# A change to a kernel

A Trainium2 kernel in Tile. Each change is traced through the code before it is run; then its result is given, and at the end why.

## The inputs

From the reference program:

~~~python
D_MODEL = 1024
BATCH = 1
SEQ = 256
DEPTH = 2
CHUNK = 64
N_MIXERS = 2
N_ATTN_LAYERS = (DEPTH + 1) // 2
N_REC_LAYERS = DEPTH // 2
N_HEADS = 16
HEAD_DIM = D_MODEL // N_HEADS
LEFT_CHUNKS = 8
BAND_CHUNKS = LEFT_CHUNKS + 1
BAND = BAND_CHUNKS * CHUNK
MAX_REL_DIST = 128
N_REL = 2 * MAX_REL_DIST + 1
NEG_INF = -1e30
D_RNN = D_MODEL
N_RG_BLOCKS = 8
RG_BLOCK = D_RNN // N_RG_BLOCKS
CONV_WIDTH = 4
RG_C = 8.0
D_FF = 4 * D_MODEL
RMS_EPS = 1e-6
DEPTH_2 = 1
HEAD_DIM_2 = 64
ATTN_WIDTH = D_MODEL // 2
N_ATTN_HEADS = ATTN_WIDTH // HEAD_DIM_2
N_KV_HEADS = 2
KV_WIDTH = N_KV_HEADS * HEAD_DIM_2
WINDOW = 128
BLOCK = 128
ROPE_THETA = 500000.0
ROTARY_DIM = HEAD_DIM_2 // 4
POOL_WINDOWS = (2, 4, 8, 16)
N_POOL_GROUPS = len(POOL_WINDOWS)
POOL_WIDTH = D_MODEL // 2
POOL_GROUP_WIDTH = POOL_WIDTH // N_POOL_GROUPS
MIX_WIDTH = ATTN_WIDTH + POOL_WIDTH
IN_WIDTH = ATTN_WIDTH + 2 * KV_WIDTH + POOL_WIDTH
D_FF_2 = 2816
EPS = 1e-6
_drawn_inputs = setup_inputs
def setup_inputs(seed=0):
    out = dict(first_inputs(seed))
    for name, value in second_inputs(seed + 1).items():
        if name != "x":
            out[name + "_2"] = value
    return out
def setup_inputs(seed=0):
    import zlib
    import numpy as np
    out = dict(_drawn_inputs(seed))
    spreads = {}
    factors = {'rec_b_ga': 28.226,
     'rec_b_gx': 8.0,
     'rec_b_o': 4.418,
     'sink_logits_2': 30.501,
     'ffn2_norm_2': 3.067}
    for name, (base, spread) in spreads.items():
        noise = np.random.default_rng([zlib.crc32(name.encode()), seed]).standard_normal(out[name].shape)
        drawn = base * np.exp(spread * noise) if base else spread * noise
        out[name] = jnp.asarray(drawn.astype(out[name].dtype))
    for name, factor in factors.items():
        out[name] = (out[name] * factor).astype(out[name].dtype)
    return out
~~~

## The kernel

This version passes the check below. Parts that the changes do not touch are left out, as marked.

~~~python
from collections import deque
from contextlib import ExitStack, contextmanager, nullcontext
import concourse.bass as bass
import concourse.tile as tile
from concourse import mybir
from concourse._compat import with_exitstack
from concourse.masks import make_identity
F32 = mybir.dt.float32
F32R = mybir.dt.float32r
AF = mybir.ActivationFunctionType
ALU = mybir.AluOpType
P = 128
T = 256
D = 1024
KD = D // P
EPS = 1e-6
NEG = -1e30
MOST = 3.0e38
NFF = 32
NFF2 = 22
URGENT = 1000
WHOLE = slice(0, 512)
HALVES = slice(0, 256), slice(256, 512)
AHEAD = 3
AFTER = ((3, 4), (4, 6))
TAIL = 5
T_N = (5, 6)
PARKED = {4: 0, 8: 1, 12: 2, 20: 3}
C_BIN, C_CW, C_CB, C_BGA, C_BGX, C_AP, C_PS = 0, 16, 48, 56, 64, 72, 80
N_COL = 84
R_MIX0, R_MLP0, R_MIX1, R_MLP1, R_FIN, R_FFN1, R_MIX2, R_FFN2, R_FIN2, R_BO = range(10)
def flat(ap):
    return ap.rearrange("p t n -> p (t n)")
def blk(x, n):
    return x[:, n * T : (n + 1) * T]
def run(gen):
    for _ in gen:
        pass
def weave(gen, n, side, late=0):
    done = 0
    for i, _ in enumerate(gen):
        upto = min(len(side), max(i + 1 - late, 0) * len(side) // n)
        while done < upto:
            side[done]()
            done += 1
    for f in side[done:]:
        f()
def rest():
    pass
class Core:
    def __init__(self, ctx, tc, a):
        self.tc = tc
        self.nc = nc = tc.nc
        self.a = a
        def pool(name, bufs, **kw):
            return ctx.enter_context(tc.tile_pool(name=name, bufs=bufs, **kw))
        self.const = pool("const", 1)
        self.raw = pool("raw", 4)
# ... lines 59 to 67 left out
        self.ps = pool("ps", 8, space=bass.MemoryType.PSUM)
        self.ident = self.const.tile([P, P], F32, name="ident")
        make_identity(nc, self.ident)
        self.mhalf = self.const.tile([P, 1], F32, name="mhalf")
        nc.vector.memset(self.mhalf, -0.5)
        self.h = [self.const.tile([P, D], F32, name=f"h{t}") for t in range(2)]
        self.plan, self.at, self.loaded, self.fetched = [], {}, 0, 0
        self.high, self.low, self.held, self.hold = {}, {}, deque(), False
        self.side, self.step = deque(), 0
        self.primed, self.home, self.limit, self.gate = [], {}, None, None
    def psum(self, name):
        return self.ps.tile([P, 512], F32, tag="ps", name=name)
    def slot(self, name):
        return self.big.tile([P, 2048], F32, tag="big", name=name)
    def split(self, hi, lo, src):
        high = self.nc.scalar.activation(hi, src, AF.Copy).ins
        return high, self.rest(lo, src, hi)
    def rest(self, lo, src, hi):
        return self.nc.vector.tensor_tensor(
            out=lo, in0=src, in1=hi.bitcast(F32), op=ALU.subtract
        ).ins
    def planned(self, name, src, n=1024):
        for i in range(src.shape[0]):
            self.at[name, i] = len(self.plan)
            self.plan.append((name, i, src[i], n))
    def load(self, upto):
        while self.loaded < min(len(self.plan), upto, self.limit or upto):
            nm, j, src, n = self.plan[self.loaded]
            if (nm, j) in self.high:
                self.loaded += 1
                continue
            self.fetch(self.loaded + 1)
            raw = self.home.pop((nm, j))
            hi = self.wh.tile([P, 1024], F32R, tag="wh", name=f"wh_{nm}_{j}")
            self.nc.scalar.activation(hi[:, :n], raw[:, :n], AF.Copy)
            self.high[nm, j] = hi
            self.held.append((nm, j, n, raw, hi))
            if not self.hold:
                self.lows()
            self.loaded += 1
    def park(self, name, i):
        src = self.plan[self.at[name, i]][2]
        raw = self.raw.tile([P, 1024], F32, tag="raw", name=f"raw_{name}_{i}")
        self.fed = self.nc.sync.dma_start(raw, src).ins
        both = self.big.tile([P, 2048], F32R, tag="big", name=f"wp_{name}_{i}")
        hi, lo = both[:, :1024], both[:, 1024:]
        self.split(hi, lo, raw)
        self.high[name, i], self.low[name, i] = hi, lo
    def fetch(self, upto):
        for i in range(max(self.loaded, self.fetched), upto):
            nm, j, src, n = self.plan[i]
            raw = self.raw.tile([P, 1024], F32, tag="raw", name=f"raw_{nm}_{j}")
            self.fed = self.nc.sync.dma_start(raw[:, :n], src).ins
            self.home[nm, j] = raw
            self.fetched = i + 1
    def lows(self, n=None):
        while self.held and n != 0:
            n = n and n - 1
            nm, j, n, raw, hi = self.held.popleft()
            lo = self.wl.tile([P, 1024], F32R, tag="wl", name=f"wl_{nm}_{j}")
            self.rest(lo[:, :n], raw[:, :n], hi[:, :n])
            self.low[nm, j] = lo
    def weights(self, name, i, low=False):
        self.load(self.at[name, i] + (1 if self.hold else 1 + AHEAD))
        if low and (name, i) not in self.low:
            self.lows()
        return (self.low if low else self.high)[name, i]
    def approach(self, name, i):
        self.end = self.at[name, i] + 1
        while self.end < len(self.plan) and self.plan[self.end][:2] in self.high:
            self.end += 1
        self.fetch(self.end + 2)
        with self.tc.issue_after(self.gate) if self.gate is not None else nullcontext():
            self.load(self.end + 2)
        self.hold, self.gate = True, None
    def nearer(self, n):
        with self.tc.issue_after(self.squared):
            self.load(self.end + n)
    def release(self):
        if self.hold:
            self.hold = False
            with self.behind():
                self.lows()
    @contextmanager
    def behind(self):
        with self.tc.issue_after(self.turned[0]), self.tc.issue_after(self.turned[1]):
            yield
    def urgent(self):
        return self.tc.high_priority(offset=URGENT)
    def first(self, f):
        with self.urgent():
            f()
    def prime(self, func, after=None):
        o = self.sm.tile([P, 1], F32, tag="prime", name=f"prime_{len(self.primed)}")
        self.primed.append(func)
        with self.tc.issue_after(after) if after is not None else nullcontext():
            self.nc.scalar.activation(o, self.mhalf, func)
    def gain(self, row, name):
        t = self.gb.tile([P, D], F32, tag="gb", name=name)
        with self.tc.issue_after(self.fed):
            self.nc.sync.dma_start(t, self.a["rows"][row : row + 1, :].to_broadcast([P, D]))
        return [t[:, n * 512 : (n + 1) * 512] for n in range(2)]
    def spread(self, row, name):
        nc = self.nc
        one = self.const.tile([1, P], F32, name="one")
        nc.vector.memset(one, 1.0)
        t = self.gb.tile([P, D], F32, tag="gb", name=f"row_{name}")
        nc.sync.dma_start(t[0:1, :], self.a["rows"][row : row + 1, :])
        out = []
        for n in range(2):
            out.append(self.psum(f"{name}_{n}"))
            nc.tensor.matmul(out[n], one, t[0:1, n * 512 : (n + 1) * 512], start=True, stop=True)
        return out
    def b_gen(self, xt, blocks, evac, fill=0, mid=(), late=(3, 4), whole=None):
        nc = self.nc
        def high(ps, chunk, fb, j, t=None):
            hi = self.weights(chunk[0], 2 * chunk[1] + j).rearrange("p (k n) -> p k n", n=256)
            for kk in range(4):
                k = 4 * j + kk
                if t is None:
                    o, x = ps, xt[:, k].rearrange("p t s n -> p (t s n)")
                else:
                    o, x = ps[:, t * T : (t + 1) * T], xt[:, k, t].rearrange("p s n -> p (s n)")
                nc.tensor.matmul(
                    o, hi[:, kk, fb * P : (fb + 1) * P], x, start=k == 0 and t != 1, stop=False
                )
        def low(ps, chunk, fb, j):
            lo = self.weights(chunk[0], 2 * chunk[1] + j, True).rearrange("p (k n) -> p k n", n=256)
            o = ps.rearrange("p (t s n) -> p t s n", t=2, s=2)[:, :, 0, :]
            for kk in range(4):
                k = 4 * j + kk
                nc.tensor.matmul(
                    o, lo[:, kk, fb * P : (fb + 1) * P], xt[:, k, :, 0, :], start=False, stop=k == KD - 1
                )
        def summed(ps, chunk, fb, j):
            hi, lo = (
                self.weights(chunk[0], 2 * chunk[1] + j, low).rearrange("p (k n) -> p k n", n=256)
                for low in (False, True)
            )
            for kk in range(4):
                k = 4 * j + kk
                for w, part in ((hi, 0), (hi, 1), (lo, 0)):
                    nc.tensor.matmul(
                        ps, w[:, kk, fb * P : (fb + 1) * P], xt[:, k, :, part, :],
                        start=k == 0 and w is hi and not part, stop=k == KD - 1 and w is lo,
                    )
        def done(chunk, fb, ps):
            evac(chunk[0], chunk[2] + fb, ps.rearrange("p (t s n) -> p t s n", t=2, s=2))
        mid = list(mid)
        first = [(c, fb) for c in blocks[:fill] for fb in range(2)]
        acc = []
        for i, (c, fb) in enumerate(first):
# ... lines 220 to 233 left out
        for i, ((c, fb), ps) in enumerate(zip(first, acc)):
# ... lines 235 to 266 left out
    def join(self, out, ps, name, bias=None, scale=1.0):
        nc = self.nc
        tb = self.tmp.tile([P, 2, P], F32, tag="tb", name=f"tb_{name}")
        if bias is None:
            nc.scalar.activation(tb, ps[:, :, 1, :], AF.Copy, scale=scale)
        else:
            nc.scalar.activation(tb, ps[:, :, 1, :], AF.Identity, bias=bias)
        if scale == 1.0:
            nc.vector.tensor_tensor(out=out, in0=ps[:, :, 0, :], in1=tb, op=ALU.add)
        else:
            nc.vector.scalar_tensor_tensor(
                out=out, in0=ps[:, :, 0, :], scalar=scale, in1=tb, op0=ALU.mult, op1=ALU.add
            )
    def stationary(self, name, src):
        parts = {}
        def chunk(i):
            if i not in parts:
                hl = [
                    self.lhs.tile([P, 512], F32R, tag=f"l{s}", name=f"l{s}_{name}_{i}") for s in range(2)
                ]
                with self.urgent():
                    self.split(hl[0], hl[1], src(i))
                parts[i] = hl
            return parts[i]
        def lhs(k, t, s):
            return chunk(k // 2)[s][:, (k % 2) * T + t * P : (k % 2) * T + (t + 1) * P]
        return lhs
    def a_gen(self, name, nk, lhs, evac, head=0, mid=(), tail=4, hook=(), late=0, half=False):
        nc = self.nc
        acc = {}
        def bank(t, n):
            if (t, n) not in acc:
                acc[t, n] = self.psum(f"a_{name}_{t}{n}")
            return acc[t, n]
        def high(k, t, n, part):
            w = self.weights(name, k)[:, n * 512 : (n + 1) * 512]
            nc.tensor.matmul(bank(t, n), lhs(k, t, part), w, start=k == 0 and not part, stop=False)
        def low(k, t, n):
            w = self.weights(name, k, True)[:, n * 512 : (n + 1) * 512]
            nc.tensor.matmul(bank(t, n), lhs(k, t, 0), w, start=False, stop=k == nk - 1)
        def mm(k, t, n):
            high(k, t, n, 0)
            high(k, t, n, 1)
            low(k, t, n)
        mid, hook = list(mid), list(hook)
        for t in range(2 if head else 0):
            for k in range(head):
                for part in range(2):
                    for n in range(2):
                        high(k, t, n, part)
                for n in range(2 if k else 0):
                    low(k - 1, t, n)
                if t == 0 and k >= head - 2 and mid:
                    mid.pop(0)()
                yield
            for n in range(2):
                low(head - 1, t, n)
        for f in mid:
            f()
        for k in range(head, nk - tail):
            for t in range(2):
                for n in range(2):
                    mm(k, t, n)
                yield
        normed = bool(hook)
        if normed:
            self.approach(name, nk - 1)
        for t in range(2):
            for n in range(2):
                for i, k in enumerate(range(nk - tail, nk)):
                    mm(k, t, n)
                    if t == 1 and n == 1 and i >= late and hook:
                        hook.pop(0)()
                        if not hook:
                            with self.urgent(), self.behind():
                                evac(1, 0, bank(1, 0), WHOLE)
                    if k == nk - 1 and not (hook and t and not n):
                        with self.urgent():
                            for cc in HALVES if half and t and n else (WHOLE,):
                                evac(t, n, bank(t, n)[:, cc], cc)
                        if normed:
                            self.nearer(AFTER[t][n])
                    yield
    def later(self, delay, f):
        self.side.append((self.step + delay, f))
    def stepped(self, gen):
        for _ in gen:
            self.step += 1
            while self.side and self.side[0][0] <= self.step:
                self.side.popleft()[1]()
            yield
    def flush(self):
        while self.side:
            self.side.popleft()[1]()
class Norm:
    def __init__(self, c, row, name, scale=None, spread=False):
        self.c, self.name, self.scale = c, name, scale
        self.g = (c.spread if spread else c.gain)(row, f"g_{name}")
        self.sums, self.hn = {}, {}
        self.x = None
    def evac(self, t, n, ps, cc=WHOLE):
        c, nc = self.c, self.c.nc
        h = self.part(c.h[t], n, cc)
        if self.scale is None:
            nc.vector.tensor_tensor(out=h, in0=ps, in1=h, op=ALU.add)
        else:
            nc.vector.scalar_tensor_tensor(
                out=h, in0=ps, scalar=self.scale, in1=h, op0=ALU.mult, op1=ALU.add
            )
        self.stat(t, n, cc)
        if n == 1 and cc.stop == 512:
            self.finish(t)
    def part(self, x, n, cc=WHOLE):
        return x[:, n * 512 + cc.start : n * 512 + cc.stop]
    def token(self, t):
        if t not in self.hn:
            self.hn[t] = self.c.tok.tile([P, D], F32, tag="hn", name=f"hn_{self.name}{t}")
        return self.hn[t]
    def stat(self, t, n, cc=WHOLE):
        self.square(t, self.part(self.c.h[t], n, cc), self.part(self.token(t), n, cc))
    def square(self, t, x, junk, i=0):
        c = self.c
        parts = self.sums.setdefault((t, i), [])
        ss = c.sm.tile([P, 1], F32, tag=f"ss{i}", name=f"ss{i}_{self.name}{t}_{len(parts)}", bufs=6)
        c.squared = c.nc.scalar.activation(
            junk, x, AF.Square, scale=1.0 / 32.0, accum_out=ss
        ).ins
        parts.append(ss)
    def sum(self, t, i=0, least=EPS):
        c = self.c
        parts = self.sums.pop((t, i))
        v = c.sm.tile([P, 1], F32, tag=f"v{i}", name=f"v{i}_{self.name}{t}")
        c.nc.vector.scalar_tensor_tensor(
            out=v, in0=parts[0], scalar=least, in1=parts[1], op0=ALU.add, op1=ALU.add
        )
        for ss in parts[2:]:
            c.nc.vector.tensor_tensor(out=v, in0=v, in1=ss, op=ALU.add)
        return v
    def power(self, v, name):
        r = self.c.sm.tile([P, 1], F32, tag="r", name=f"r_{name}")
        self.c.nc.gpsimd.tensor_tensor(out=r, in0=v, in1=self.c.mhalf, op=ALU.pow)
        return r
    def finish(self, t):
        r = self.power(self.sum(t), f"{self.name}{t}")
        for n in range(2):
            self.c.nc.vector.scalar_tensor_tensor(
                out=self.part(self.hn[t], n), in0=self.part(self.c.h[t], n), scalar=r, in1=self.g[n],
                op0=ALU.mult, op1=ALU.mult,
            )
    def turned(self, t):
        def half(n):
            c = self.c
            if self.x is None:
                self.x = c.xt.tile([P, KD, 2, 2, P], F32R, tag="xt", name=f"xt_{self.name}")
            ps = c.psum(f"tr_{self.name}{t}_{n}")
            for i in range(4):
                c.nc.tensor.transpose(
                    ps[:, i * P : (i + 1) * P], self.hn[t][:, n * 512 + i * P : n * 512 + (i + 1) * P],
                    c.ident,
                )
            k = slice(4 * n, 4 * n + 4)
            with c.urgent():
                c.turned = c.split(
                    self.x[:, k, t, 0, :], self.x[:, k, t, 1, :], ps.rearrange("p (k n) -> p k n", n=P)
                )
        return [lambda: half(0), lambda: half(1)]
class Norm2(Norm):
    def __init__(self, c, row, row2, name):
        super().__init__(c, row, name)
        self.g2 = c.gain(row2, f"g2_{name}")
        self.r = {}
    def evac(self, t, n, ps, cc=WHOLE):
        c, nc = self.c, self.c.nc
        h, hn = (self.part(x, n, cc) for x in (c.h[t], self.token(t)))
        nc.vector.tensor_tensor(out=hn, in0=ps, in1=h, op=ALU.add)
        nc.vector.tensor_tensor(out=h, in0=hn, in1=self.g[n][:, cc], op=ALU.mult)
        for i, src in enumerate((hn, h)):
            junk = c.tmp.tile([P, 512], F32, tag="s", name=f"junk{i}_{self.name}{t}{n}{cc.start}", bufs=4)
            self.square(t, src, junk[:, cc], i)
        if n == 1 and cc.stop == 512:
            self.finish(t)
    def finish(self, t):
        c, nc = self.c, self.c.nc
        v, u = self.sum(t), self.sum(t, 1, 0.0)
        w = c.sm.tile([P, 1], F32, tag="w", name=f"w_{self.name}{t}")
        nc.vector.scalar_tensor_tensor(out=w, in0=v, scalar=EPS, in1=u, op0=ALU.mult, op1=ALU.add)
        r12 = self.power(w, f"{self.name}{t}_2")
        self.r[t] = self.power(v, f"{self.name}{t}")
        for n in range(2):
            nc.vector.scalar_tensor_tensor(
                out=self.part(self.hn[t], n), in0=self.part(c.h[t], n), scalar=r12, in1=self.g2[n],
                op0=ALU.mult, op1=ALU.mult,
            )
    def turned(self, t):
        first, second = super().turned(t)
        def after():
            second()
            with self.c.behind():
                for u in range(2):
                    self.c.nc.scalar.activation(self.c.h[u], self.c.h[u], AF.Copy, scale=self.r[u])
        return [first, after if t else second]
class Last(Norm):
    def __init__(self, c, row, name, out, scale):
        super().__init__(c, row, name, scale)
        self.out = out
    def stat(self, t, n, cc=WHOLE):
        c, nc = self.c, self.c.nc
        h = self.part(c.h[t], n, cc)
        junk = c.tmp.tile([P, 512], F32, tag="s", name=f"junk_{self.name}{t}{n}{cc.start}", bufs=4)
        if t and n and cc.start:
            parts = self.sums[t, 0]
            ss = c.sm.tile([P, 1], F32, tag="ss0", name=f"ss0_{self.name}_last", bufs=6)
# ... lines 479 to 487 left out
    def gained(self, t, n):
        self.c.nc.vector.tensor_tensor(
            out=self.part(self.token(t), n), in0=self.part(self.c.h[t], n), in1=self.g[n], op=ALU.mult
        )
    def finish(self, t):
        nc = self.c.nc
        r = self.power(self.sum(t), f"{self.name}{t}")
        if t:
            self.gained(t, 1)
        for n in (1, 0):
            hn = self.part(self.hn[t], n)
            if n:
                nc.vector.tensor_scalar_mul(hn, hn, r)
            else:
                nc.scalar.activation(hn, hn, AF.Copy, scale=r)
            nc.sync.dma_start(self.out[0, t * P : (t + 1) * P, n * 512 : (n + 1) * 512], hn)
@with_exitstack
def forward(ctx: ExitStack, tc, a, out):
    nc = tc.nc
    c = Core(ctx, tc, a)
    ctx.enter_context(tc.manual_schedule(engines={mybir.EngineType.PE}))
    def fetch(t):
        for n in range(2):
            cc = slice(n * 512, (n + 1) * 512)
            nc.sync.dma_start(c.h[t][:, cc], a["x"][0, t * P : (t + 1) * P, cc])
    norm = Norm(c, R_MIX0, "mix0", spread=True)
    fetch(0)
    c.planned("v", a["w_v"])
    with c.urgent():
        for n in range(2):
            norm.stat(0, n)
        norm.finish(0)
    c.hold = True
    c.load(1)
    for i, f in enumerate(norm.turned(0)):
        f()
        with c.behind():
            if not i:
                c.lows()
            else:
                c.hold = False
            c.load(2 + i)
            if not i:
                fetch(1)
    with c.urgent(), c.behind():
        for n in range(2):
            norm.stat(1, n)
# ... lines 535 to 539 left out
    def mlp_plan(i):
        c.planned(f"m{i}", a["w_m1"][i])
        c.planned(f"n{i}", a["w_m2"][i])
    def ffn_plan(i):
        for j in range(NFF2 // 2):
            c.planned(f"g{i}_{j}", a[f"w_g{i}"][2 * j : 2 * j + 2])
            c.planned(f"u{i}_{j}", a[f"w_u{i}"][2 * j : 2 * j + 2])
        c.planned(f"d{i}", a[f"w_d{i}"])
# ... lines 548 to 552 left out
    for half in range(2):
        c.planned(f"i{half}", a["w_qkv2"][4 * half : 4 * half + 4], 768)
        c.planned(f"p{half}", a["w_pc"][2 * half : 2 * half + 2])
    c.planned("mo", a["w_mo"])
    ffn_plan(2)
    cols = c.const.tile([P, N_COL], F32, name="cols")
    norm = attention(c, norm, cols)
    norm = mlp(c, 0, norm, lambda: Norm(c, R_MIX1, "mix1"))
    norm = recurrent(c, norm, cols)
    norm = mlp(c, 1, norm, lambda: Norm2(c, R_FIN, R_FFN1, "ffn1"))
    norm = ffn(c, 1, norm, lambda: Norm(c, R_MIX2, "mix2", 0.5))
    norm = mixer(c, norm, cols)
    ffn(c, 2, norm, lambda: Last(c, R_FIN2, "fin2", out, 0.5))
def attention(c, norm, cols):
    nc, a = c.nc, c.a
    xt = norm.x
    vt = c.slot("vt")
    def evac_v(t, n, ps, cc):
        nc.scalar.activation(vt[:, t * D + n * 512 : t * D + (n + 1) * 512], ps, AF.Copy)
    run(c.a_gen(
        "v", KD, lambda k, t, s: xt[:, k, t, s, :], evac_v, head=5, mid=norm.turned(1), tail=3,
    ))
    qt, kt, ot = c.slot("qt"), c.slot("kt"), c.slot("ot")
    bias = [c.slot(f"bias{i}") for i in range(2)]
    for i in range(2):
        nc.sync.dma_start(bias[i], a["bias"][i])
        nc.gpsimd.memset(bias[i].rearrange("p (h u) -> p h u", u=T)[0:64, :, 192:256], NEG)
    def evac(name, f, ps):
        dst = blk(qt if name[0] == "q" else kt, f)
        with c.urgent():
            c.join(
                dst.rearrange("p (t n) -> p t n", n=P), ps, f"{name}_{f}",
                scale=0.125 if name[0] == "q" else 1.0,
            )
    state = {}
    def scores(f):
        ps = [c.psum(f"s_{f}_{e}") for e in range(2)]
        for t in (1, 0):
            for e in range(2):
                p0 = e * 64
                q, k = blk(qt, f)[p0 : p0 + 64, :], blk(kt, f)[p0 : p0 + 64, :]
                nc.tensor.matmul(
                    ps[e][:, t * 128 : t * 256 + 128], q[:, t * 128 : (t + 1) * 128],
                    k[:, 0 : (t + 1) * 128], start=True, stop=True,
                )
        for e in range(2):
            hd = 2 * f + e
            b = blk(bias[hd // 8], hd % 8)
            s = c.tmp.tile([P, 512], F32, tag="s", name=f"sc_{hd}", bufs=4)
            nm, sums, rc = (c.sm.tile([P, 2], F32, tag=f"a{i}", name=f"a{i}_{hd}") for i in range(3))
            parts = ((0, slice(0, 128), b[:, 128:256]), (1, slice(128, 384), b))
            for t, cc, bb in parts:
                nc.vector.tensor_tensor_reduce(
                    out=s[:, cc], in0=ps[e][:, cc], in1=bb, scale=-1.0, scalar=MOST,
                    op0=ALU.add, op1=ALU.min, accum_out=nm[:, t : t + 1],
                )
            for t, cc, bb in parts:
                nc.scalar.activation(
                    s[:, cc], s[:, cc], AF.Exp, bias=nm[:, t : t + 1], scale=-1.0,
                    accum_out=sums[:, t : t + 1],
                )
            nc.vector.reciprocal(out=rc, in_=sums)
            for t, cc, bb in parts:
                nc.vector.tensor_scalar_mul(s[:, cc], s[:, cc], rc[:, t : t + 1])
            state["s", hd] = s
    def turn(hd):
        s = state.pop(("s", hd))
        pp = c.psum(f"pt_{hd}")
        for i in range(3):
            cc = slice(i * P, (i + 1) * P)
            nc.tensor.transpose(pp[:, cc], s[:, cc], c.ident)
        pt = c.tmp.tile([P, 512], F32, tag="pt", name=f"pts_{hd}", bufs=2)
        c.last = c.gate = nc.scalar.activation(pt[:, 0:384], pp[:, 0:384], AF.Copy).ins
        state["pt", hd] = pt
    def apply(f):
        oc = c.psum(f"o_{f}")
        for t in range(2):
            for e in range(2):
                hd = 2 * f + e
                pt = state["pt", hd]
                nc.tensor.matmul(
                    oc[e * 64 : (e + 1) * 64, t * 128 : 256], vt[:, t * D + hd * 64 : t * D + (hd + 1) * 64],
                    pt[:, t * 256 : t * 128 + 256], start=t == 0, stop=t == 1,
                )
        nc.scalar.activation(blk(ot, f), oc[:, 0:256], AF.Copy)
    def pairs(first, last):
        side = []
        for i in range(first, last):
            if i < 8:
                side.append(lambda i=i: scores(i))
            else:
                side.append(rest)
            if 0 <= i - 2 < 8:
                side.append(lambda i=i: apply(i - 2))
            if 0 <= i - 1 < 8:
                side.append(lambda i=i: turn(2 * i - 2))
                side.append(lambda i=i: turn(2 * i - 1))
        return [lambda f=f: c.first(f) for f in side]
    for j in range(4):
        gen = c.b_gen(xt, [(f"q{j}", 0, 2 * j), (f"k{j}", 0, 2 * j)], evac)
        weave(gen, 8, pairs(2 * j - 2, 2 * j) if j else [], late=1)
        if not j:
            nc.sync.dma_start(cols, a["cols"])
            decay(c, cols)
    norm = Norm(c, R_MLP0, "mlp0")
    gen = c.a_gen(
        "ao", KD, c.stationary("ao", lambda i: ot[:, i * 512 : (i + 1) * 512]), norm.evac,
        hook=norm.turned(0),
    )
    weave(gen, 7, pairs(6, 10))
    return norm
def mlp(c, layer, norm, following):
    nc = c.nc
    z = [c.slot(f"z{layer}_{i}") for i in range(NFF // 8)]
    c.prime((AF.Sigmoid, AF.Silu)[layer], c.last)
    def evac(name, f, ps):
        s = c.tmp.tile([P, 2, P], F32, tag="e0", name=f"s_m{layer}_{f}")
        c.join(s, ps, f"m{layer}_{f}")
        nc.vector.scalar_tensor_tensor(
            out=blk(z[f // 8], f % 8), in0=flat(s), scalar=0.0, in1=flat(s), op0=ALU.max, op1=ALU.mult
        )
    blocks = [(f"m{layer}", i, 2 * i) for i in range(NFF // 2)]
    run(c.b_gen(norm.x, blocks, evac, fill=3, mid=norm.turned(1)))
    norm = following()
    lhs = c.stationary(f"n{layer}", lambda i: z[i // 4][:, (i % 4) * 512 : (i % 4 + 1) * 512])
    gen = c.a_gen(f"n{layer}", NFF, lhs, norm.evac, hook=norm.turned(0), late=1 if layer else 0, tail=T_N[layer])
    for step, _ in enumerate(gen):
        if not layer and step % 2 and step // 2 in PARKED:
            c.park("r", PARKED[step // 2])
    return norm
def decay(c, cols):
    nc = c.nc
    p = cols[:, C_AP : C_AP + 8]
    ab, e, z, z2, poly, coef = (c.const.tile([P, 8], F32, name=f"sp{i}") for i in range(6))
    nc.scalar.activation(ab, p, AF.Abs)
    nc.scalar.activation(e, ab, AF.Exp, scale=-1.0)
    nc.vector.tensor_scalar_add(z, e, 2.0)
    nc.vector.reciprocal(out=z, in_=z)
    nc.vector.tensor_tensor(out=z, in0=z, in1=e, op=ALU.mult)
    nc.vector.tensor_tensor(out=z2, in0=z, in1=z, op=ALU.mult)
    nc.vector.memset(poly, 1.0 / 19.0)
    for n in range(17, 0, -2):
        nc.vector.tensor_tensor(out=poly, in0=poly, in1=z2, op=ALU.mult)
        nc.vector.tensor_scalar_add(poly, poly, 1.0 / n)
    nc.vector.tensor_tensor(out=poly, in0=poly, in1=z, op=ALU.mult)
    nc.vector.tensor_scalar(out=ab, in0=p, scalar1=-1.0, scalar2=0.0, op0=ALU.mult, op1=ALU.max)
    nc.vector.scalar_tensor_tensor(out=poly, in0=poly, scalar=2.0, in1=ab, op0=ALU.mult, op1=ALU.add)
    nc.vector.tensor_scalar_mul(coef, poly, -8.0)
    nc.vector.tensor_scalar_mul(e, poly, -4.0)
    c.coef, c.halved = coef, e
def recurrent(c, norm, cols):
# ... lines 704 to 706 left out
    bo = c.gain(R_BO, "b_o")
    last = {}
    def col(i, n):
        return cols[:, i + n : i + n + 1]
    def act(out, in_, func, after=None, **kw):
        if after is None:
            last[func] = nc.scalar.activation(out, in_, func, **kw).ins
        else:
            with c.tc.issue_after(last[after]):
                last[func] = nc.scalar.activation(out, in_, func, **kw).ins
    def gates(n):
        for i, (dst, cb) in enumerate(((rr, C_BGA), (ig, C_BGX))):
            gp = c.psum(f"g{i}_{n}")
            w = gw[:, (i * 8 + n) * P : (i * 8 + n + 1) * P]
            nc.tensor.matmul(gp[:, 0:T], w, blk(xc, n), start=True, stop=True)
            act(blk(dst, n), gp[:, 0:T], AF.Sigmoid, bias=col(cb, n))
        act(blk(th, n), blk(rr, n), AF.Tanh, scale=c.halved[:, n : n + 1])
        nc.gpsimd.tensor_tensor(out=blk(ig, n), in0=blk(ig, n), in1=blk(xc, n), op=ALU.mult)
        if n == 7:
            scans()
    def scans():
        for n in range(4):
            q = slice(n * 512, (n + 1) * 512)
            act(th[:, q], th[:, q], AF.Sqrt, after=AF.Tanh, scale=-1.0)
            nc.vector.tensor_tensor(out=ig[:, q], in0=ig[:, q], in1=th[:, q], op=ALU.mult)
        for n in range(8):
            act(blk(rr, n), blk(rr, n), AF.Exp, after=AF.Sqrt, scale=c.coef[:, n : n + 1])
            if n % 2:
                q = slice((n - 1) * T, (n + 1) * T)
# ... lines 736 to 740 left out
    def evac(name, n, ps):
        if n >= 8:
            nc.scalar.activation(blk(yy, n - 8), ps, AF.Identity, bias=col(C_BIN, n))
            return
        xp = c.tmp.tile([P, 3 + T], F32, tag="e0", name=f"xp_{n}")
        nc.gpsimd.memset(xp[:, 0:3], 0.0)
        if n >= 6:
            nc.scalar.activation(xp[:, 3:], ps, AF.Identity, bias=col(C_BIN, n))
        else:
            c.join(xp[:, 3:].rearrange("p (t n) -> p t n", n=P), ps, f"x{n}", bias=col(C_BIN, n))
        x = blk(xc, n)
        nc.scalar.activation(x, xp[:, 0:T], AF.Identity, scale=col(C_CW, n), bias=col(C_CB, n))
        for tap in range(1, 4):
            nc.vector.scalar_tensor_tensor(
                out=x, in0=xp[:, tap : tap + T], scalar=col(C_CW + 8 * tap, n), in1=x,
                op0=ALU.mult, op1=ALU.add,
            )
        c.later((8, 8, 8, 8, 6, 6, 3, 3)[n], lambda: c.first(lambda: gates(n)))
# ... lines 759 to 775 left out
def ffn(c, which, norm, following):
# ... lines 777 to 779 left out
    def evac(name, f, ps):
        s = c.tmp.tile([P, 2, P], F32, tag="e0", name=f"s_{name}_{f}")
        c.join(s, ps, f"{name}_{f}")
        if name[0] == "g":
            gates[f] = c.tmp.tile([P, 512], F32, tag="pt", name=f"sg_{name}_{f}", bufs=2)[:, 0:T]
            c.last = nc.scalar.activation(gates[f], flat(s), AF.Silu).ins
        else:
            nc.vector.tensor_tensor(
                out=blk(z[f // 8], f % 8), in0=flat(s), in1=gates.pop(f), op=ALU.mult
            )
    blocks = [(f"{gu}{which}_{i}", 0, 2 * i) for i in range(NFF2 // 2) for gu in "gu"]
    run(c.b_gen(norm.x, blocks, evac, fill=3, mid=norm.turned(1), late=(4, 4) if which == 1 else (3, 4)))
    norm = following()
    if which == 1:
        c.prime(AF.Exp, c.last)
    lhs = c.stationary(f"d{which}", lambda i: z[i // 4][:, (i % 4) * 512 : (i % 4 + 1) * 512])
    hook = [] if isinstance(norm, Last) else norm.turned(0)
    run(c.a_gen(f"d{which}", NFF2, lhs, norm.evac, hook=hook, tail=TAIL if hook else 4, half=not hook))
    return norm
def mixer(c, norm, cols):
    nc, a = c.nc, c.a
    xt = norm.x
    rope = c.const.tile([P, 2, 2, 16], F32, name="rope")
    nc.sync.dma_start(rope, a["rope"])
    sink = c.const.tile([P, 8], F32, name="sink")
    nc.sync.dma_start(sink, a["sink"][0:1, :].to_broadcast([P, 8]))
    less = c.const.tile([P, 8], F32, name="less")
    with c.tc.issue_after(c.squared):
        nc.vector.tensor_scalar_mul(less, sink, -1.0)
    pm, pools, mix, ro, rot = (c.slot(f"mix{i}") for i in range(5))
    nc.sync.dma_start(pm, a["pm"])
    nc.sync.dma_start(pools[:, 1024:1536], a["pw"])
    pt, pw = pools[:, 0:1024], pools[:, 1024:1536]
    qr, kr, vt = ro[:, 0:1024], ro[:, 1024:1280], ro[:, 1280:1536]
    mask = pools[:, 1536:2048].rearrange("p (t n) -> p t n", n=T)
# ... lines 815 to 823 left out
    acc = {}
    def qkv(k, t, low=None, ns=(0, 1)):
        for n in ns:
            cc = slice(512 * n, 512 + 256 * n)
            if (t, n) not in acc:
                acc[t, n] = c.psum(f"qk_{t}{n}")
            product(acc[t, n][:, : cc.stop - cc.start], k, t, (f"i{k // 4}", k % 4, cc), low)
    def pooled(k, t, low=None):
        if (t, 2) not in acc:
            acc[t, 2] = c.psum(f"pc_{t}")
        cc = slice((k % 2) * 512, (k % 2 + 1) * 512)
        product(acc[t, 2], k, t, (f"p{k // 4}", k % 4 // 2, cc), low)
    def product(o, k, t, piece, low):
        name, i, cc = piece
        if not low:
            hi = c.weights(name, i)[:, cc]
            nc.tensor.matmul(o, xt[:, k, t, 0, :], hi, start=k == 0, stop=False)
            nc.tensor.matmul(o, xt[:, k, t, 1, :], hi, start=False, stop=False)
        if low is not False:
            lo = c.weights(name, i, True)[:, cc]
            nc.tensor.matmul(o, xt[:, k, t, 0, :], lo, start=False, stop=k == KD - 1)
    def rotate(t):
        qk = acc[t, 0], acc[t, 1]
        tq = rot[:, t * 640 : (t + 1) * 640].rearrange("p (h d) -> p h d", d=64)
        nc.scalar.activation(
            tq[:, 0:8, :].rearrange("p (j g) d -> p g j d", g=2),
            qk[0].rearrange("p (g j d) -> p g j d", g=2, d=64), AF.Copy, scale=0.125,
        )
        c.rotated = nc.scalar.activation(flat(tq[:, 8:10, :]), qk[1][:, 0:128], AF.Copy).ins
        nc.vector.tensor_copy(vt[:, t * P : (t + 1) * P], qk[1][:, 128:256])
        cos = rope[:, t, 0:1, :].to_broadcast([P, 10, 16])
        sa = c.tmp.tile([P, 10, 16], F32, tag="ra", name=f"ra_{t}", bufs=1)
        sb = c.tmp.tile([P, 10, 16], F32, tag="rb", name=f"rb_{t}", bufs=1)
        nc.vector.tensor_tensor(out=sa, in0=tq[:, :, 0:16], in1=cos, op=ALU.mult)
        for o, i in ((0, 8), (8, 0)):
            nc.vector.tensor_tensor(
                out=sb[:, :, o : o + 8], in0=tq[:, :, i : i + 8],
                in1=rope[:, t, 1:2, o : o + 8].to_broadcast([P, 10, 8]), op=ALU.mult,
            )
        nc.vector.tensor_tensor(out=tq[:, :, 0:16], in0=sa, in1=sb, op=ALU.add)
        return tq
    def turn_qk(t, tq):
        ps, pk = c.psum(f"qt2_{t}"), c.psum(f"kt2_{t}")
        nc.tensor.transpose(pk[:, 0:P], flat(tq[:, 8:10, :]), c.ident)
        for j in range(4):
            nc.tensor.transpose(
                ps[:, j * P : (j + 1) * P], flat(tq[:, 2 * j : 2 * j + 2, :]), c.ident
            )
        nc.vector.tensor_copy(kr[:, t * P : (t + 1) * P], pk[:, 0:P])
        return nc.vector.tensor_copy(
            qr.rearrange("p (j s) -> p j s", s=T)[:, :, t * P : (t + 1) * P],
            ps.rearrange("p (j n) -> p j n", n=P),
        ).ins
    mid = norm.turned(1)
    for t in range(2):
        for k in range(4):
            qkv(k, t, False)
        for k in range(4):
            pooled(k, t, False)
            if t == 0 and k < 2:
                mid.pop(0)()
    c.release()
    for t in range(2):
        for k in range(4):
            qkv(k, t, True)
            pooled(k, t, True)
    c.limit = c.at["mo", 0]
    tq, turned = [], []
    for t in range(2):
        for n in range(2):
            for k in range(4, 8):
                qkv(k, t, ns=(n,))
        with c.urgent():
            tq.append(rotate(t))
    c.load(c.limit)
    c.fetch(c.limit + 4)
    for t in range(2):
        with c.urgent():
            turned.append(turn_qk(t, tq[t]))
        for k in range(4, 8):
            pooled(k, t)
        with c.urgent():
            nc.scalar.activation(pt[:, t * 512 : (t + 1) * 512], acc[t, 2], AF.Copy)
    c.limit, c.hold = None, True
    with c.tc.issue_after(c.rotated):
        c.load(c.at["mo", 0] + 4)
    c.hold = False
    with c.tc.issue_after(turned[1]):
        c.lows(2)
    def pool_gen():
        dd = {}
        def mean(g):
            ps = c.psum(f"pd_{g}")
            for t, out, start, stop in (
                (1, slice(120, T), True, False), (0, slice(120, 136), False, True), (0, slice(0, 120), True, True),
            ):
                nc.tensor.matmul(
                    ps[:, out], pt[:, t * 512 + g * P : t * 512 + (g + 1) * P],
                    blk(pm, g * 2 + t)[:, out], start=start, stop=stop,
                )
            dd[g] = c.tmp.tile([P, T], F32, tag="e0", name=f"pdd_{g}")
            with c.urgent():
                nc.vector.tensor_copy(dd[g], ps[:, 0:T])
        def mixed(g):
            py = c.psum(f"py_{g}")
            nc.tensor.matmul(py[:, 0:T], pw[:, g * P : (g + 1) * P], dd.pop(g), start=True, stop=True)
            nc.scalar.activation(
                blk(mix, 4 + g), py[:, 0:T], AF.Copy, scale=cols[:, C_PS + g : C_PS + g + 1]
            )
        for g in range(5):
            if g < 4:
                mean(g)
            if g:
                mixed(g - 1)
            yield
    state = {}
    def scores(j):
        ps = [c.psum(f"s2_{j}_{e}") for e in range(2)]
        for t in range(2):
            for e in range(2):
                q, k = blk(qr, j)[e * 64 : (e + 1) * 64, :], kr[e * 64 : (e + 1) * 64, :]
                nc.tensor.matmul(
                    ps[e][:, t * T : (t + 1) * T], q[:, t * P : (t + 1) * P], k, start=True, stop=True
                )
        for e in range(2):
            hd = j + 4 * e
            s = c.tmp.tile([P, 2, T], F32, tag="s", name=f"s2s_{hd}", bufs=4)
            nm, sums, es, rc = (
                c.sm.tile([P, 2], F32, tag=f"a{i}", name=f"m{i}_{hd}") for i in range(4)
            )
            for t in range(2):
                nc.vector.tensor_tensor_reduce(
                    out=s[:, t, :], in0=ps[e][:, t * T : (t + 1) * T], in1=mask[:, t, :], scale=-1.0,
                    scalar=less[:, hd : hd + 1], op0=ALU.add, op1=ALU.min, accum_out=nm[:, t : t + 1],
                )
            for t in range(2):
                nc.scalar.activation(
                    s[:, t, :], s[:, t, :], AF.Exp, bias=nm[:, t : t + 1], scale=-1.0,
                    accum_out=sums[:, t : t + 1],
                )
            nc.scalar.activation(es, nm, AF.Exp, bias=sink[:, hd : hd + 1])
            nc.vector.tensor_tensor(out=rc, in0=sums, in1=es, op=ALU.add)
            nc.vector.reciprocal(out=rc, in_=rc)
            for t in range(2):
                nc.vector.tensor_scalar_mul(s[:, t, :], s[:, t, :], rc[:, t : t + 1])
            state["s", hd] = s
    def turn(hd):
        s = state.pop(("s", hd))
        pp = c.psum(f"p2_{hd}")
        for kt in range(2):
            for t in range(2):
                nc.tensor.transpose(
                    pp[:, (2 * kt + t) * P : (2 * kt + t + 1) * P], s[:, t, kt * P : (kt + 1) * P], c.ident
                )
        pts = c.tmp.tile([P, 2, T], F32, tag="pt", name=f"pt2_{hd}", bufs=2)
        c.last = c.gate = nc.scalar.activation(pts, pp.rearrange("p (t n) -> p t n", n=T), AF.Copy).ins
        state["pt", hd] = pts
    def apply(j):
        oc = c.psum(f"o2_{j}")
        for kt in range(2):
            for e in range(2):
                nc.tensor.matmul(
                    oc[e * 64 : (e + 1) * 64, 0:T], vt[:, kt * P + e * 64 : kt * P + (e + 1) * 64],
                    state["pt", j + 4 * e][:, kt, :], start=kt == 0, stop=kt == 1,
                )
        nc.scalar.activation(blk(mix, j), oc[:, 0:T], AF.Copy)
    c.first(lambda: scores(0))
    c.lows()
    side = [lambda: scores(1), rest, rest, rest, rest, rest]
    for i in range(4):
        side += [lambda i=i: turn(i), lambda i=i: turn(i + 4)]
        side += [lambda i=i: scores(i + 2)] if i < 2 else [rest]
        side += [lambda i=i: apply(i)]
    norm = Norm(c, R_FFN2, "ffn2")
    lhs = c.stationary("mo", lambda i: mix[:, (i + 2) % 4 * 512 : ((i + 2) % 4 + 1) * 512])
    def both():
        yield from pool_gen()
        yield from c.a_gen("mo", KD, lhs, norm.evac, hook=norm.turned(0))
    weave(both(), 12, [lambda f=f: c.first(f) for f in side])
    c.prime(AF.Silu, c.last)
    return norm
def pool_matrix():
    import numpy as np
    m = np.zeros((4, T, T), np.float32)
    for gi, w in enumerate((2, 4, 8, 16)):
        half = w // 2
        for t in range(T):
            for lo, hi in ((t - half, t + half - 1), (t - half + 1, t + half)):
                lo, hi = max(lo, 0), min(hi + 1, T)
                m[gi, lo:hi, t] += np.float32(0.5) / np.float32(hi - lo)
            m[gi, t, t] -= 1
    return m
def rope_tables():
    import numpy as np
    f = np.float32
    inv = f(500000.0) ** (-np.arange(0, 16, 2, dtype=f) / f(16))
    ang = np.arange(T, dtype=f)[:, None] * inv.astype(f)[None, :]
    cos, sin = np.cos(ang).astype(f), np.sin(ang).astype(f)
    both = np.stack([np.concatenate([cos, cos], 1), np.concatenate([-sin, sin], 1)], 1)
    return both.reshape(2, P, 2, 16).transpose(1, 0, 2, 3)
def toeplitz(rel):
    import numpy as np
    b = np.concatenate([np.repeat(rel[:, 256:257], 127, axis=1), rel[:, :0:-1]], axis=1)
    w = np.lib.stride_tricks.sliding_window_view(b, T, axis=1)[:, ::-1]
    return w.reshape(2, 8, P, T).transpose(0, 2, 1, 3).reshape(2, P, 2048)
def laid_out(i):
    import numpy as np
    def stationary(w):
        f = w.shape[1]
        v = w.reshape(2, 4, P, f // 256, 256).transpose(3, 0, 2, 1, 4)
        return v.reshape(f // 128, P, 1024)
    def moving(w):
        return w.reshape(-1, P, w.shape[1])
    def feat(v):
        return v.reshape(-1, P).T
# ... lines 1039 to 1042 left out
    out = {
        "x": i["x"],
        "rows": np.concatenate([
            i["norm_mix"][0:1], i["norm_mlp"][0:1], i["norm_mix"][1:2], i["norm_mlp"][1:2],
            i["norm_final"][None], i["ffn1_norm_2"], i["mix_norm_2"], i["ffn2_norm_2"],
            i["final_norm_2"][None], i["rec_b_o"],
        ]),
        "cols": np.concatenate(
            [feat(i["rec_b_in"][0])]
            + [feat(i["rec_conv_w"][0, j]) for j in range(4)]
            + [feat(i["rec_conv_b"][0]), i["rec_b_ga"][0].T, i["rec_b_gx"][0].T]
            + [feat(i["rec_a_param"][0]), feat(i["pool_scale_2"][0])], axis=1,
        ),
        "bias": toeplitz(i["attn_rel_bias"][0]),
        "w_qk": stationary(qkv[:, :2048]),
        "w_v": moving(qkv[:, 2048:]),
# ... lines 1059 to 1069 left out
        ])),
        "sink": i["sink_logits_2"],
        "pw": i["pool_w_2"][0].transpose(1, 0, 2).reshape(P, 512),
        "pm": pool_matrix().reshape(4, 2, P, T).transpose(2, 0, 1, 3).reshape(P, 2048),
# ... lines 1074 to 1080 left out
def kernel(**inputs):
    import numpy as np
    import concourse.bacc as bacc
    from concourse.bass_utils import run_bass_kernel_spmd
    nc = bacc.Bacc("TRN2", target_bir_lowering=False, num_devices=1)
    arrays, aps = {}, {}
    for name, v in laid_out({k: np.asarray(v) for k, v in inputs.items()}).items():
        arrays[f"in_{name}_dram"] = v
        aps[name] = nc.dram_tensor(
            f"in_{name}_dram", v.shape, mybir.dt.from_np(v.dtype), kind="ExternalInput"
        ).ap()
    out = nc.dram_tensor("out_0_dram", (1, T, D), F32, kind="ExternalOutput").ap()
# ... lines 1093 to 1097 left out
~~~

## The check

Each version is built for the chip and then run in the instruction-level simulator with its race detector on. The run must end, and the outputs must be finite and agree with the reference within bounds. A version can fail by a data race, a semaphore race, a deadlock, NaN or inf, wrong values, a read of memory that it has not written, or a refusal by the build. The simulator fills memory that was never written with NaN and refuses most reads of bytes that still belong to an earlier tile. Tile gives a tile its slot at its first write; tiles of one tag take their slots in the order in which the code first writes them, while other ready work may be reordered; a deadlock over slots is found when the kernel is built. The race detector takes semaphore waits and drains, with what follows from them, as order. Queue order serves between TensorE's matmuls and transposes, except in the row-tile case below; on another engine it does not order a compute instruction's write after an earlier compute instruction's read, whatever the distance. It also counts as data races, when nothing orders them, two engines on one PSUM bank and 32-partition quadrant, reads included; two matmuls from different row tiles of one tiling mode into one bank and quadrant; and two Pool instructions in which different Q7 cores both read or both write the same 16 partitions, the cores being counted from each operand's start partition. A wait on an engine's compute instruction covers its earlier compute instructions. Most reads of SBUF or PSUM bytes last written under another tensor's name are refused, padding included.

## Change 1, to the kernel above

~~~diff
--- before.py
+++ after.py
@@ -36,10 +36,10 @@
 def run(gen):
     for _ in gen:
         pass
-def weave(gen, n, side, late=0):
+def weave(gen, n, side):
     done = 0
     for i, _ in enumerate(gen):
-        upto = min(len(side), max(i + 1 - late, 0) * len(side) // n)
+        upto = min(len(side), (i + 1) * len(side) // n)
         while done < upto:
             side[done]()
             done += 1
@@ -120,17 +120,16 @@
             self.fed = self.nc.sync.dma_start(raw[:, :n], src).ins
             self.home[nm, j] = raw
             self.fetched = i + 1
-    def lows(self, n=None):
-        while self.held and n != 0:
-            n = n and n - 1
+    def lows(self, most=None):
+        for _ in range(len(self.held) if most is None else min(most, len(self.held))):
             nm, j, n, raw, hi = self.held.popleft()
             lo = self.wl.tile([P, 1024], F32R, tag="wl", name=f"wl_{nm}_{j}")
             self.rest(lo[:, :n], raw[:, :n], hi[:, :n])
             self.low[nm, j] = lo
     def weights(self, name, i, low=False):
         self.load(self.at[name, i] + (1 if self.hold else 1 + AHEAD))
-        if low and (name, i) not in self.low:
-            self.lows()
+        while low and (name, i) not in self.low:
+            self.lows(1)
         return (self.low if low else self.high)[name, i]
     def approach(self, name, i):
         self.end = self.at[name, i] + 1
@@ -579,11 +578,9 @@
         nc.gpsimd.memset(bias[i].rearrange("p (h u) -> p h u", u=T)[0:64, :, 192:256], NEG)
     def evac(name, f, ps):
         dst = blk(qt if name[0] == "q" else kt, f)
-        with c.urgent():
-            c.join(
-                dst.rearrange("p (t n) -> p t n", n=P), ps, f"{name}_{f}",
-                scale=0.125 if name[0] == "q" else 1.0,
-            )
+        c.join(
+            dst.rearrange("p (t n) -> p t n", n=P), ps, f"{name}_{f}", scale=0.125 if name[0] == "q" else 1.0
+        )
     state = {}
     def scores(f):
         ps = [c.psum(f"s_{f}_{e}") for e in range(2)]
@@ -622,7 +619,7 @@
             cc = slice(i * P, (i + 1) * P)
             nc.tensor.transpose(pp[:, cc], s[:, cc], c.ident)
         pt = c.tmp.tile([P, 512], F32, tag="pt", name=f"pts_{hd}", bufs=2)
-        c.last = c.gate = nc.scalar.activation(pt[:, 0:384], pp[:, 0:384], AF.Copy).ins
+        c.last = nc.scalar.activation(pt[:, 0:384], pp[:, 0:384], AF.Copy).ins
         state["pt", hd] = pt
     def apply(f):
         oc = c.psum(f"o_{f}")
@@ -650,7 +647,7 @@
         return [lambda f=f: c.first(f) for f in side]
     for j in range(4):
         gen = c.b_gen(xt, [(f"q{j}", 0, 2 * j), (f"k{j}", 0, 2 * j)], evac)
-        weave(gen, 8, pairs(2 * j - 2, 2 * j) if j else [], late=1)
+        weave(gen, 8, pairs(2 * j - 2, 2 * j) if j else [])
         if not j:
             nc.sync.dma_start(cols, a["cols"])
             decay(c, cols)
@@ -860,7 +857,7 @@
                 out=sb[:, :, o : o + 8], in0=tq[:, :, i : i + 8],
                 in1=rope[:, t, 1:2, o : o + 8].to_broadcast([P, 10, 8]), op=ALU.mult,
             )
-        nc.vector.tensor_tensor(out=tq[:, :, 0:16], in0=sa, in1=sb, op=ALU.add)
+        c.spun = nc.vector.tensor_tensor(out=tq[:, :, 0:16], in0=sa, in1=sb, op=ALU.add).ins
         return tq
     def turn_qk(t, tq):
         ps, pk = c.psum(f"qt2_{t}"), c.psum(f"kt2_{t}")
@@ -907,9 +904,10 @@
     c.limit, c.hold = None, True
     with c.tc.issue_after(c.rotated):
         c.load(c.at["mo", 0] + 4)
-    c.hold = False
+    with c.tc.issue_after(c.spun):
+        c.lows(1)
     with c.tc.issue_after(turned[1]):
-        c.lows(2)
+        c.lows(3)
     def pool_gen():
         dd = {}
         def mean(g):
@@ -927,9 +925,10 @@
         def mixed(g):
             py = c.psum(f"py_{g}")
             nc.tensor.matmul(py[:, 0:T], pw[:, g * P : (g + 1) * P], dd.pop(g), start=True, stop=True)
-            nc.scalar.activation(
-                blk(mix, 4 + g), py[:, 0:T], AF.Copy, scale=cols[:, C_PS + g : C_PS + g + 1]
-            )
+            with c.urgent():
+                nc.scalar.activation(
+                    blk(mix, 4 + g), py[:, 0:T], AF.Copy, scale=cols[:, C_PS + g : C_PS + g + 1]
+                )
         for g in range(5):
             if g < 4:
                 mean(g)
@@ -961,7 +960,7 @@
                     s[:, t, :], s[:, t, :], AF.Exp, bias=nm[:, t : t + 1], scale=-1.0,
                     accum_out=sums[:, t : t + 1],
                 )
-            nc.scalar.activation(es, nm, AF.Exp, bias=sink[:, hd : hd + 1])
+            c.weighed = nc.scalar.activation(es, nm, AF.Exp, bias=sink[:, hd : hd + 1]).ins
             nc.vector.tensor_tensor(out=rc, in0=sums, in1=es, op=ALU.add)
             nc.vector.reciprocal(out=rc, in_=rc)
             for t in range(2):
@@ -988,18 +987,35 @@
                 )
         nc.scalar.activation(blk(mix, j), oc[:, 0:T], AF.Copy)
     c.first(lambda: scores(0))
-    c.lows()
-    side = [lambda: scores(1), rest, rest, rest, rest, rest]
-    for i in range(4):
-        side += [lambda i=i: turn(i), lambda i=i: turn(i + 4)]
-        side += [lambda i=i: scores(i + 2)] if i < 2 else [rest]
-        side += [lambda i=i: apply(i)]
+    at = c.at["mo", 0]
+    def more(n):
+        c.fetch(at + n)
+        with c.tc.issue_after(c.weighed):
+            c.load(at + n)
+    first = c.first
+    after = (
+        lambda: first(lambda: scores(1)),
+        rest,
+        rest,
+        lambda: first(lambda: turn(0)),
+        lambda: more(5),
+        lambda: (first(lambda: turn(4)), c.lows(1)),
+        lambda: (first(lambda: (scores(2), apply(0))), more(6)),
+        lambda: first(lambda: turn(1)),
+        lambda: (first(lambda: (turn(5), scores(3))), more(7)),
+        lambda: (first(lambda: (apply(1), turn(2))), c.lows(1)),
+        lambda: (first(lambda: turn(6)), more(8)),
+        lambda: (first(lambda: (apply(2), turn(3))), c.lows(1)),
+        lambda: (first(lambda: (turn(7), apply(3))), c.lows()),
+    )
     norm = Norm(c, R_FFN2, "ffn2")
     lhs = c.stationary("mo", lambda i: mix[:, (i + 2) % 4 * 512 : ((i + 2) % 4 + 1) * 512])
     def both():
         yield from pool_gen()
         yield from c.a_gen("mo", KD, lhs, norm.evac, hook=norm.turned(0))
-    weave(both(), 12, [lambda f=f: c.first(f) for f in side])
+    for i, _ in enumerate(both()):
+        if i < len(after):
+            after[i]()
     c.prime(AF.Silu, c.last)
     return norm
 def pool_matrix():
~~~

### Trace

1. Hunks in order.
 - `weave`: `late` is gone, so side work comes one step earlier.
 - `lows(most)` pops at most `most` held entries (tag `wl`). `weights` now pops one at a time until its own low exists.
 - Attention `evac`: `join` loses its raised priority.
 - Attention `turn`: no longer sets `c.gate`. `weave(..., late=1)` loses `late`.
 - `rotate`: records `c.spun`.
 - Mixer load of "mo": `c.hold = False` is removed; `lows(2)` becomes `lows(1)` and `lows(3)`.
 - `mixed`: its activation becomes urgent.
 - Mixer `scores`: records `c.weighed`.
 - Mixer tail: `c.lows()` and the weave become a 13-entry `after` table with `more(5..8)` (tags `raw`, `wh`) and calls of `lows`.

2. `weave` in attention. For j=1 the sides are `pairs(0, 2)`, beginning with `scores(0)`. It reads `blk(qt, 0)` and `blk(kt, 0)`, written by `evac` in the j=0 generator, which `weave` exhausts before j=1 starts. For j=3, `pairs(4, 6)` reads blocks 4 and 5, written at j=2. `turn(hd)` still follows `scores`, and `apply(i-2)` precedes `turn(2*i-2)`, so the two `pt` slots turn over as they did. Does anything lean on the missing priority? It only moves ready work; dependencies between `join` and the score matmuls are kept by Tile. Closed.

3. `while low and (name, i) not in self.low: self.lows(1)` would spin for ever if `held` were empty with the low missing. Every non-parked load does `self.held.append(...)`, and `park` fills `self.low` itself. `load` runs first in `weights`, so the entry is in one of the two places. Closed by that append.

4. `c.gate` in attention is now never set. `approach` tests `if self.gate is not None else nullcontext()`, and `__init__` sets it to None. Only an ordering hint is lost.

5. Table timing. `pool_gen` yields 5 times (i=0..4). `a_gen("mo", 8, ..., tail=4)` has head=0, so k=0..3 by t=0,1 yields 8 times (i=5..12). The table has entries 0..12. `approach` runs after entry 12, followed by the tail k=4..7.

6. Do the attention operands exist in time? `lhs` chunk 0 is `mix[:, 1024:1536]` (pool blocks 4, 5), chunk 1 blocks 6, 7: both come from `mixed`, finished by i=4. Chunk 2 (k=4, 5) is blocks 0, 1, from `apply(0)` at i=6 and `apply(1)` at i=9. Chunk 3 is blocks 2, 3, from `apply(2)` at i=11 and `apply(3)` at i=12. All precede the tail.
 Tag `pt` (2 slots): turn 0, 4, apply 0; turn 1, 5, apply 1; turn 2, 6, apply 2; turn 3, 7, apply 3. Each third write follows the read that frees its slot. Tag `s` (4): `scores(2)` at i=6 follows turns 0 and 4; `scores(3)` at i=8 follows turns 1 and 5 in the same entry. PSUM: four "mo" accumulators leave four of the 8 banks for scores (2), turns and applies. No cycle here.

7. "mo" weights through the table, by `held`. `c.load(c.at["mo", 0] + 4)` under hold gives {0,1,2,3}, filling the 4 `raw` slots. `lows(1)` and `lows(3)` leave {}. `more(5)`: {4}. i=5: {}. `more(6)`: {5}. `more(7)`: {5,6}. i=9: {6}. `more(8)`: {6,7}. i=11: {7}. i=12, `c.lows()`: {}. Raw slots are always freed by a subtract already written. `weights("mo", k)` then finds high and low for every k. This part is consistent.

8. What does the removed `c.hold = False` leave? `c.hold` stays True: `lows` does not touch it, and `release` is not called again in `mixer`. So `approach("mo", 7)` is entered with hold True. It runs `self.load(self.end + 2)` and only afterwards `self.hold, self.gate = True, None`. In `load`, `if not self.hold: self.lows()` is now skipped. Call the next plan entries e0..e5: g2_0 rows 0, 1; u2_0 rows 0, 1; g2_1 rows 0, 1. Formerly e0 and e1 got their lows at once, freeing their raws. Now `held` = {e0, e1}.

9. The tail then calls `self.nearer(AFTER[t][n])`: (0,0) loads to end+3, (0,1) to end+4, (1,0) to end+4, (1,1) to end+6. Nothing pops `held` in between, since `weights("mo", k, True)` finds its lows present. So `held` becomes {e0..e5}: six raws waiting for their subtract, where `self.raw = pool("raw", 4)` has four slots. Before the change it was {e2..e5}: exactly four.

10. Is this only a delay? The DMA of e4 needs the slot of e0's raw, which is free once both the activation of e0's high and `self.rest` for e0's low have run. That subtract is written only by a later `lows`. Other ready work may pass the waiting DMA, so the question is whether the subtract of e0 can run before the high of e4 is needed.

11. The consumer is `ffn(c, 2, ...)`: `b_gen(norm.x, blocks, evac, fill=3, mid=norm.turned(1), late=(3, 4))`. `blocks[:3]` are g2_0, u2_0, g2_1, so the fill uses e0..e5, and block 2 uses e4 and e5. While hold is True, `release` does `with self.behind(): self.lows()`, and `behind` places the DVE subtracts after `self.turned[1]`, the split that follows the norm's transposes. If that is the split of `turned(1)`, the subtract of e0 waits for those PE transposes.

12. PE runs in written order: `tc.manual_schedule(engines={mybir.EngineType.PE})`. If a high matmul on e4 stands before the last transposes of `turned(1)`, the ring is: matmul on e4 → high of e4 → DMA of e4 → raw slot of e0 → subtract of e0 → `turned[1]` → transposes of `turned(1)` → matmul on e4. The fill body of `b_gen`, with the place of `release` and the meaning of `late`, is left out. What is printed fits the ring: six (chunk, fb) entries, of which 4 and 5 use e4 and e5, and `late=(3, 4)` if those are the entries after which the transposes come. The mixer shows the same shape: highs of t=0 with `mid` popped among `pooled`, which is already the fifth plan entry, and `c.release()` only after all the highs.

13. Could a low request break the ring earlier? `weights(..., low=True)` would pop e0 without `behind`, but low products come after the highs in the fill if it follows the mixer's pattern. If the unseen body released before touching block 2 and after both transposes, the version would survive with a delay.

14. Remaining places. `c.spun` is a DVE instruction, so `issue_after` orders the first subtract of "mo" behind it with no back edge. `c.weighed` is an activation of the latest `scores` written; `more` orders activations behind it, and that score work needs no later "mo" weight. The urgent activation in `mixed` reads `py`, written just before. No new operand has an unusual memory or dtype.

15. Weighing. Data order and slot reuse inside the mixer close. The fault is the state left behind: hold True on entry to `approach` puts six raws in a four-slot tag, and their release is ordered behind transposes that probably stand behind a consumer of the fifth raw. The forecast is a slot deadlock, found when the kernel is built. The residual doubt is the unseen fill body of `b_gen`.

Verdict before the run: it deadlocks (chance of passing: 13 in 100).

### Result

The version deadlocked.

~~~text
DeadlockException: Deadlock detected!
Tile raw_g2_1_0_8181 (needed by I-8182, InstDMACopy from kernel.py::120) is waiting for a slot of tag 'raw' of pool 'raw' (bufs=4); all of that tag's slots are held by raw_g2_0_0_8068, raw_g2_0_1_8070, raw_u2_0_0_8100, raw_u2_0_1_8125.
If the tiles on a line above must be live at the same time, raise bufs= for their tag or give some of them another tag.
  line 1109, in kernel: with tile.TileContext(nc) as tc:
~~~

## Trying a fix

Steps 8 to 10 found this fault: `raw_g2_1_0_8181` is their e4, and the four holders, `raw_g2_0_0_8068` to `raw_u2_0_1_8125`, are e0 to e3 in the `bufs=4` tag `raw`. The repair must make `hold` false after the last `more`, before `approach`.

~~~diff
--- before.py
+++ after.py
@@ -1007,5 +1007,5 @@
         lambda: (first(lambda: turn(6)), more(8)),
         lambda: (first(lambda: (apply(2), turn(3))), c.lows(1)),
-        lambda: (first(lambda: (turn(7), apply(3))), c.lows()),
+        lambda: (first(lambda: (turn(7), apply(3))), c.release()),
     )
     norm = Norm(c, R_FFN2, "ffn2")
~~~

Entry 12 runs just before `approach`. `release` drains `held` and clears `hold`, so `approach` writes the subtracts of e0 and e1 at once; `nearer` then leaves e2 to e5, four raws for four slots, as in the passing kernel. The `behind` edge goes to the mixer norm's own splits, whose transposes need no "mo" weight and stand in PE's written order ahead of every matmul that does, so it closes no ring. The left-out size of `wl` and a race in the new table order remain small risks. Chance of passing: 90 in 100.

The patched version passed the check.

The run confirms that the deadlock is gone and that neither `wl` nor the table order stopped the check; the patched version was not run on a chip. The patch cures the fault and gives up no part of the change; only the last "mo" subtract gains a `behind` edge, to earlier splits. "must make `hold` false after the last `more`, before `approach`" is too strict: `approach` itself could clear it before its own `load`.

## Why change 1 failed

The deciding rule is that a slot wait which cannot end stops the build; the check states it, and the message shows the wait. Before the change, `c.hold = False` stood right after the "mo" load, so the first `load` in `approach` wrote its subtracts at once. That the ring closes through the TensorE's written order and `behind()` is likely; the fill body of `b_gen` is left out.

On a chip. The build stops while the instructions are being ordered, so no program exists and nothing reaches a chip.

The trace in hindsight. The forecast was right. Step 8 decided it, by finding hold True on entry to `approach`; steps 9 and 10 counted the waiting raws against the slots and named the tile that waits.

False in step 9: "(1,0) to end+4". The guard `not (hook and t and not n)` skips both `evac` and `self.nearer(AFTER[t][n])` at t=1, n=0, because `hook` is first popped at t=1, n=1, so that call is never made. The count does not change: (0,1) had already loaded to end+4.

False in step 6: turn 1 is not in the entry of `scores(3)`. It stands at i=7, one entry earlier, so the order that the step needs holds. False in step 12: in the mixer `c.release()` does not follow all the highs. It follows those of k=0 to 3; the highs of k=4 to 7 come after it.

Steps 11 to 13 rested on the left-out fill of `b_gen`. The failing run settles that the version does not survive with a delay, and the patched version shows that clearing `hold` before `approach` is enough; the exact ring stays likely.

To carry over. When a change removes the reset of a mode flag such as `c.hold`, follow the flag to the next function that reads it before setting it, and count the tiles then kept waiting against the `bufs` of their tag.
